# A change to a kernel

A Trainium2 kernel in raw Bass. Each change is traced through the code before it is run; then its result is given, and at the end why.

## The inputs

From the reference program:

~~~python
D_MODEL = 1024
BATCH = 1
SEQ = 256
DEPTH = 1
N_ATTN_HEADS = 8
HEAD_DIM = 64
D_ATTN = N_ATTN_HEADS * HEAD_DIM
ROT_DIM = HEAD_DIM // 4
ROPE_THETA = 500000.0
MOBA_BLOCK = 256
MOBA_TOPK = 3
MOBA_Q_CHUNK = 32
N_SSM_HEADS = 16
SSM_HEAD_DIM = 64
D_SSM = N_SSM_HEADS * SSM_HEAD_DIM
SSM_GROUPS = 2
SSM_HEADS_PER_GROUP = N_SSM_HEADS // SSM_GROUPS
D_STATE = 128
CONV_K = 4
SSD_CHUNK = 256
D_CONV = D_SSM + 2 * SSM_GROUPS * D_STATE
DT_MIN = 0.001
DT_MAX = 0.1
D_MIX = D_ATTN + D_SSM
D_IN_PROJ = 3 * D_ATTN + D_SSM + D_CONV + N_SSM_HEADS
SPLIT_POINTS = (D_ATTN, 2 * D_ATTN, 3 * D_ATTN, 3 * D_ATTN + D_SSM, 3 * D_ATTN + D_SSM + D_CONV)
D_FF = 2816
FFN_RESIDUAL_WEIGHT = 0.5
EPS = 1e-6
kernel_name = "hymba_moba_ssd_macaron_layer"
_drawn_inputs = setup_inputs
def setup_inputs(seed: int = 0) -> dict:
    key = jax.random.key(seed)
    ks = jax.random.split(key, 20)
    f32 = jnp.float32
    def normal(k, shape, scale):
        return jax.random.normal(k, shape, f32) * scale
    def gain(k, shape):
        return 1.0 + 0.02 * jax.random.normal(k, shape, f32)
    dt_init = jnp.exp(jax.random.uniform(ks[9], (DEPTH, N_SSM_HEADS), f32,
                                         math.log(DT_MIN), math.log(DT_MAX)))
    return {
        "x": normal(ks[0], (BATCH, SEQ, D_MODEL), 1.0),
        "ffn1_norm": gain(ks[1], (DEPTH, D_MODEL)),
        "ffn1_w1": normal(ks[2], (DEPTH, D_MODEL, D_FF), D_MODEL ** -0.5),
        "ffn1_w3": normal(ks[3], (DEPTH, D_MODEL, D_FF), D_MODEL ** -0.5),
        "ffn1_w2": normal(ks[4], (DEPTH, D_FF, D_MODEL), D_FF ** -0.5),
        "mix_norm": gain(ks[5], (DEPTH, D_MODEL)),
        "w_in": normal(ks[6], (DEPTH, D_MODEL, D_IN_PROJ), D_MODEL ** -0.5),
        "conv_w": normal(ks[7], (DEPTH, CONV_K, D_CONV), CONV_K ** -0.5),
        "conv_b": normal(ks[8], (DEPTH, D_CONV), 0.01),
        "dt_bias": dt_init + jnp.log(-jnp.expm1(-dt_init)),
        "A_log": jnp.log(jax.random.uniform(ks[10], (DEPTH, N_SSM_HEADS), f32, 1.0, 16.0)),
        "D_skip": 1.0 + 0.1 * jax.random.normal(ks[11], (DEPTH, N_SSM_HEADS), f32),
        "attn_out_norm": gain(ks[12], (DEPTH, D_ATTN)),
        "ssd_out_norm": gain(ks[13], (DEPTH, D_SSM)),
        "w_out": normal(ks[14], (DEPTH, D_MIX, D_MODEL), D_MIX ** -0.5),
        "ffn2_norm": gain(ks[15], (DEPTH, D_MODEL)),
        "ffn2_w1": normal(ks[16], (DEPTH, D_MODEL, D_FF), D_MODEL ** -0.5),
        "ffn2_w3": normal(ks[17], (DEPTH, D_MODEL, D_FF), D_MODEL ** -0.5),
        "ffn2_w2": normal(ks[18], (DEPTH, D_FF, D_MODEL), D_FF ** -0.5),
        "final_norm": gain(ks[19], (D_MODEL,)),
    }
def setup_inputs(seed=0):
    import zlib
    import numpy as np
    out = dict(_drawn_inputs(seed))
    spreads = {}
    factors = {'ffn1_norm': 4.797,
     'conv_b': 7.336,
     'attn_out_norm': 6.924,
     'ssd_out_norm': 4.88,
     'ffn2_norm': 8.0,
     'final_norm': 2.846}
    for name, (base, spread) in spreads.items():
        noise = np.random.default_rng([zlib.crc32(name.encode()), seed]).standard_normal(out[name].shape)
        drawn = base * np.exp(spread * noise) if base else spread * noise
        out[name] = jnp.asarray(drawn.astype(out[name].dtype))
    for name, factor in factors.items():
        out[name] = (out[name] * factor).astype(out[name].dtype)
    return out
~~~

## The kernel

This version passes the check below. Parts that the changes do not touch are left out, as marked.

~~~python
from contextlib import ExitStack
import numpy as np
import concourse.bass as bass
from concourse import mybir
P = 128
SEQ, D, F = 256, 1024, 2816
TT = SEQ // P
KD = D // P
HEADS, HD, ROT = 8, 64, 16
D_ATTN = HEADS * HD
SH, SP_, GROUPS = 16, 64, 2
D_SSM = SH * SP_
N_STATE, TAPS = 128, 4
D_CONV = D_SSM + 2 * GROUPS * N_STATE
D_IN = 3 * D_ATTN + D_SSM + D_CONV + SH
D_MIX = D_ATTN + D_SSM
CT = D_CONV // P
# ... lines 18 to 25 left out
CONV_ORDER = (8, 9, 10, 11, 0, 1, 2, 3, 4, 5, 6, 7)
CHUNKS = ("z0", "z1", "q", "k", "v")
M_CHUNK = {"z0": 0, "z1": 16, "q": 20, "k": 24, "v": 28}
M_CONV, M_OUT = 4, 32
CHUNK_COL = {"q": 0, "k": D_ATTN, "v": 2 * D_ATTN, "z0": 3 * D_ATTN, "z1": 3 * D_ATTN + 512}
OUT_ROWS = (4, 5, 6, 7, 8, 9, 10, 11, 0, 1, 2, 3)
MIX_HALVES = 12 + 4 * len(CHUNKS) + 12
MIX_UNITS = MIX_HALVES // 2
MIX_HALF0 = 6 * FI
FFN_UNIT0 = (0, MIX_UNIT0 + MIX_UNITS)
FFN_HALF0 = (0, MIX_HALF0 + MIX_HALVES)
# ... lines 37 to 50 left out
    return c
def build(nc, x_in, w1s, w3s, w2s, norms, w_in, conv_w, conv_b, dt_bias, A_log, D_skip,
          attn_norm, ssd_norm, w_out, consts, out):
    f32, f32r = mybir.dt.float32, mybir.dt.float32r
    ALU, ACT, AX = mybir.AluOpType, mybir.ActivationFunctionType, mybir.AxisListType
    with ExitStack() as ctx:
        def sb(name, shape, dtype=f32):
            return ctx.enter_context(nc.sbuf_tensor(name, shape, dtype))
        def sem(name):
            return ctx.enter_context(nc.semaphore(name))
        raw = sb("raw", [P, RAW_SLOTS, 2 * HALF])
        w_hi = sb("w_hi", [P, HALF_SLOTS, HALF], f32r)
        w_lo = sb("w_lo", [P, HALF_SLOTS, HALF], f32r)
        x = sb("x", [P, TT, D])
        hT_hi = sb("hT_hi", [P, 12, SEQ], f32r)
        hT_lo = sb("hT_lo", [P, 12, SEQ], f32r)
        normed = sb("normed", [P, TT, D_MIX])
        norm_w = sb("norm_w", [P, 2, D])
        mix_w = sb("mix_w", [P, D_MIX])
        cst = sb("cst", [P, C_END])
        ident_r = sb("ident_r", [P, P], f32r)
        mask_r = sb("mask_r", [P, P], f32r)
        small = sb("small", [P, 2, SH])
        conv_rows = sb("conv_rows", [(TAPS + 1) * CT, P])
        conv_p = sb("conv_p", [P, TAPS + 1, CT])
        wdt = sb("wdt", [P, KD, SH])
        wdt_hi = sb("wdt_hi", [P, KD, SH], f32r)
        wdt_lo = sb("wdt_lo", [P, KD, SH], f32r)
        sumsq = sb("sumsq", [P, 2, 10])
# ... lines 80 to 92 stand in the diff
        dts = sb("dts", [P, 8, TT, SH])
        csT_hi = sb("csT_hi", [SH, SEQ], f32r)
        csT_lo = sb("csT_lo", [SH, SEQ], f32r)
        cb = sb("cb", [P, GROUPS, 384])
        decay = sb("decay", [P, 2, 384])
        mix_m = sb("mix_m", [P, 2, 384])
        q_tok = sb("q_tok", [P, TT, D_ATTN])
        k_tok = sb("k_tok", [P, TT, D_ATTN])
        v_tok = sb("v_tok", [P, TT, D_ATTN])
        rot_t = sb("rot_t", [P, TT, HEADS, ROT])
        qT = sb("qT", [P, HEADS // 2, SEQ])
        kT = sb("kT", [P, HEADS // 2, SEQ])
        probs, probsT = decay, mix_m
        row_max = sb("row_max", [P, HEADS, TT])
        row_bias = sb("row_bias", [P, HEADS, TT])
        row_sum = sb("row_sum", [P, TT, HEADS])
        row_inv = sb("row_inv", [P, TT, HEADS])
        bank = ctx.enter_context(nc.psum_tensor("bank", [P, 8, 512], f32))
        G_BANK, U_BANK = 4, 5
        T_BANKS = (6, 7)
        ident, tri = cst[:, C_ID:C_ID + P], cst[:, C_TRI:C_TRI + SEQ]
        cos_t = cst[:, C_COS:C_COS + TT * ROT].rearrange("p (t r) -> p t r", t=TT)
        sin_t = cst[:, C_SIN:C_SIN + TT * ROT].rearrange("p (t r) -> p t r", t=TT)
        skip16, alog16 = (small[:, j, :] for j in range(2))
        x_loaded = [sem(f"x_loaded{t}") for t in range(TT)]
        first_loaded = [sem(f"first_loaded{k}") for k in range(3)]
        consts_loaded = sem("consts_loaded")
        params_loaded = sem("params_loaded")
        mix_w_loaded = sem("mix_w_loaded")
        norm_loaded = [sem(f"norm_loaded{n}") for n in range(4)]
        raw_loaded = [sem(f"raw_loaded{s}") for s in range(RAW_SLOTS)]
# ... lines 124 to 130 stand in the diff
        x_ready = sem("x_ready")
        sq_ready = sem("sq_ready")
        rstd_ready = sem("rstd_ready")
        pool_step = sem("pool_step")
        scaled = sem("scaled")
        transposed = sem("transposed")
        hT_hi_ready = sem("hT_hi_ready")
        hT_ready = sem("hT_ready")
        gate_done = sem("gate_done")
        up_done = sem("up_done")
        down_done = sem("down_done")
        silu_ready = sem("silu_ready")
        gu_ready = sem("gu_ready")
# ... lines 144 to 150 stand in the diff
        conv_p_ready = sem("conv_p_ready")
        dtT_done = sem("dtT_done")
        dtT_ready = sem("dtT_ready")
        dt_done = sem("dt_done")
        z0_first = sem("z0_first")
        dt_arg = sem("dt_arg")
        dt_exp = sem("dt_exp")
        a_ready = sem("a_ready")
        cs_done = sem("cs_done")
        cs_tok_ready = sem("cs_tok_ready")
        csT_done = sem("csT_done")
        csT_ready = sem("csT_ready")
        tap_ready = sem("tap_ready")
        taps_done = sem("taps_done")
        xbc_ready = sem("xbc_ready")
        cb_done = sem("cb_done")
        cb_ready = sem("cb_ready")
        xT_done = sem("xT_done")
        x_tok_ready = sem("x_tok_ready")
        skip_ready = sem("skip_ready")
        proj_out = sem("proj_out")
        bc_done = sem("bc_done")
        decay_ready = sem("decay_ready")
        m_ready = sem("m_ready")
        y_done = sem("y_done")
        y_added = sem("y_added")
        gated = sem("gated")
        rotated = sem("rotated")
# ... lines 179 to 212 left out
        def mix_load(eng, u):
            s = (MIX_UNIT0 + u) % RAW_SLOTS
            dst = raw[:, s, :]
            if by_columns(2 * u):
                c = 3 * D_ATTN + D_SSM + CONV_ORDER[2 * u - M_CONV] * P
# ... lines 218 to 229 left out
        def _(sp):
# ... lines 231 to 254 left out
            for t in range(TT):
                for c in range(2):
                    sp.wait_ge(final_ready, 2 * t + c + 1)
                    cols = slice(c * 512, (c + 1) * 512)
                    sp.dma_start(out[t * P:(t + 1) * P, cols], normed[:, t, cols]).then_inc(out_stored, 16)
            sp.wait_ge(out_stored, 16 * 2 * TT)
        @block.gpsimd
        def _(pool):
            steps = [0]
            def step(ins):
                steps[0] += 1
                ins.then_inc(pool_step, 1)
                pool.wait_ge(pool_step, steps[0])
            step(pool.memset(minus_half[:, :], -0.5))
            def rsqrt(order, col, width):
                pool.wait_ge(sq_ready, order)
                m = mean_sq[:, col:col + 1]
                if width == D:
                    step(pool.tensor_scalar(m, sumsq[:, 0, col:col + 1], sumsq[:, 1, col:col + 1], EPS, ALU.add, ALU.add))
                else:
                    step(pool.tensor_scalar(m, sumsq[:, 0, col:col + 1], 1.0 / width, EPS, ALU.mult, ALU.add))
                pool.tensor_tensor(rstd[:, col:col + 1], m, minus_half[:, :], ALU.pow).then_inc(rstd_ready, 1)
            def rotate(tok):
                v = tok[:, :, :].rearrange("p t (h d) -> p t h d", h=HEADS)
                for t in range(TT):
                    r = v[:, t, :, 0:ROT]
                    sn = sin_t[:, t, :].unsqueeze(1).to_broadcast([P, HEADS, ROT])
                    cs = cos_t[:, t, :].unsqueeze(1).to_broadcast([P, HEADS, ROT])
                    hr = ROT // 2
                    pool.tensor_tensor(rot_t[:, t, :, 0:hr], r[:, :, hr:ROT], sn[:, :, 0:hr], ALU.mult)
                    step(pool.tensor_tensor(rot_t[:, t, :, hr:ROT], r[:, :, 0:hr], sn[:, :, hr:ROT], ALU.mult))
                    step(pool.tensor_tensor(r, r, cs, ALU.mult))
                    pool.tensor_tensor(r, r, rot_t[:, t, :, :], ALU.add).then_inc(rotated, 1)
# ... lines 288 to 290 left out
            pool.dma_start(conv_rows[0:TAPS * CT, :], conv_w.rearrange("k (c p) -> (k c) p", p=P)).then_inc(params_loaded, 16)
            pool.dma_start(conv_rows[TAPS * CT:, :], conv_b.rearrange("(c p) -> c p", p=P)).then_inc(params_loaded, 16)
# ... lines 293 to 296 left out
            pool.dma_start(mix_w[:, 0:D_ATTN], attn_norm.partition_broadcast(P)).then_inc(mix_w_loaded, 16)
            pool.dma_start(mix_w[:, D_ATTN:], ssd_norm.partition_broadcast(P)).then_inc(mix_w_loaded, 16)
# ... lines 299 to 305 left out
            for t in range(TT):
                for j in range(2):
                    pool.wait_ge(x_tok_ready, 2 * j + t + 1)
                    pool.tensor_tensor(
                        normed[:, t, D_ATTN + j * 512:D_ATTN + (j + 1) * 512].rearrange("p (h d) -> p h d", d=SP_),
                        x_tok[:, t, j * 512:(j + 1) * 512].rearrange("p (h d) -> p h d", d=SP_),
                        skip16[:, 8 * j:8 * j + 8].unsqueeze(2).to_broadcast([P, 8, SP_]), ALU.mult).then_inc(skip_ready, 1)
# ... lines 313 to 318 left out
            rotate(k_tok)
# ... lines 320 to 327 left out
        def _(act):
            def split_hi(slot, src, loaded, count, columns):
                act.wait_ge(loaded, count)
                dst = w_hi[:, slot, :]
                act.activation(by_tile(dst) if columns else dst, src, ACT.Copy).then_inc(hi_ready, 1)
            def ffn_hi(n, i, odd, kind):
                _, slot, src = ffn_half(n, i, odd, kind)
                u0 = FFN_UNIT0[n] + kind
                split_hi(slot, src, raw_loaded[u0 % RAW_SLOTS], i * 16 + 16 * (u0 // RAW_SLOTS + 1), kind < 2)
            def first_hi(kind):
                _, slot, src = ffn_half(0, 0, 0, kind)
                split_hi(slot, src, first_loaded[kind], 16, kind < 2)
            def mix_hi(m):
                if HALF_SLOTS <= m < MIX_HALVES:
                    act.wait_ge(half_used, m - HALF_SLOTS + 1)
                _, slot, src = mix_half(m)
                u = MIX_UNIT0 + m // 2
                split_hi(slot, src, raw_loaded[u % RAW_SLOTS], 16 * (u // RAW_SLOTS + 1), by_columns(m))
            def square_x(n, t, c):
                if n:
                    act.wait_ge(x_ready, 4 * (n - 1) + 2 * t + c + 1)
                cols, r = slice(c * 512, (c + 1) * 512), 2 * (n % 2) + t
                act.activation(normed[:, t, cols], x[:, t, cols], ACT.Square, scale=D ** -0.5,
                               accum_out=sumsq[:, c, r:r + 1]).then_inc(sq_ready, 1)
            def hT_hi_part(count, bank_n, row, t):
                act.wait_ge(transposed, count)
                act.activation(hT_hi[:, row:row + 4, t * P:(t + 1) * P],
                               bank[:, bank_n, :].rearrange("p (k c) -> p k c", k=4), ACT.Copy).then_inc(hT_hi_ready, 1)
            def norm_hi(n, t):
                for j in range(2):
                    hT_hi_part(hT_count(n) + 2 * t + j + 1, T_BANKS[j], 4 * j, t)
# ... lines 359 to 365 stand in the diff
                i2, odd2 = (i, 1) if not odd else (i + 1, 0)
                ffn_hi(n, i2, odd2, 0)
                ffn_hi(n, i2, odd2, 1)
                gate(n, i, odd)
                if not (isinstance(i, int) and i + odd == 0):
                    act.wait_ge(down_done, (FT - 1) * n + 2 * i + odd)
                ffn_hi(n, i2, odd2, 2)
            def ffn_steps(n):
                ffn_step(n, 0, 0)
                ffn_step(n, 0, 1)
                with act.Fori(1, FI - 1) as i:
                    ffn_step(n, i, 0)
                    ffn_step(n, i, 1)
                ffn_step(n, FI - 1, 0)
            act.dma_start(norm_w[:, 0, :], norms[0].partition_broadcast(P)).then_inc(norm_loaded[0], 16)
            act.dma_start(cst[:, :], consts).then_inc(consts_loaded, 16)
            for t in range(TT):
# ... lines 383 to 390 stand in the diff
            ffn_steps(0)
            act.wait_ge(params_loaded, 16 * 6)
            act.activation(wdt_hi[:, :, :], wdt[:, :, :], ACT.Copy).then_inc(wdt_hi_ready, 1)
            act.activation(ident_r[:, :], ident, ACT.Copy).then_inc(consts_r, 1)
            act.activation(mask_r[:, :], cst[:, C_MASK:C_MASK + P], ACT.Copy).then_inc(consts_r, 1)
            act.wait_ge(conv_rows_T, 1)
            act.activation(conv_p[:, :, :], bank[:, 7, 0:(TAPS + 1) * CT].rearrange("p (k c) -> p k c", c=CT),
                           ACT.Copy).then_inc(conv_p_ready, 1)
            mix_hi(0)
            mix_hi(1)
            gate(0, FI - 1, 1)
            square_x(1, 0, 0)
            square_x(1, 0, 1)
            square_x(1, 1, 0)
            act.wait_ge(down_done, FT - 1)
            mix_hi(2)
            norm_hi(1, 0)
            square_x(1, 1, 1)
            mix_hi(3)
            norm_hi(1, 1)
            mix_hi(4)
            mix_hi(5)
            def chunk_out(c, t, func, dst):
                if c == "z0" and t == 0:
                    act.wait_ge(z0_first, 1)
                else:
                    act.wait_ge(half_used, M_CHUNK[c] + 4)
                act.activation(dst[:, t, :], bank[:, chunk_bank(c) + t, :], func).then_inc(proj_out, 1)
            def first_tap(j):
# ... lines 420 to 433 stand in the diff
                    act.activation(x_tok[:, t, j * 512:(j + 1) * 512], bank[:, 6 + t, :], ACT.Copy).then_inc(x_tok_ready, 1)
            def decay_exp(h):
                act.wait_ge(bc_done, h + 1)
                if h >= 2:
                    act.wait_ge(m_ready, 2 * (h - 1))
                for s, (a, b) in enumerate(((0, 256), (256, 384))):
                    act.activation(decay[:, h % 2, a:b], bank[:, 4 + h % 2, a:b], ACT.Exp,
                                   bias=dts[:, 7, s, h:h + 1]).then_inc(decay_ready, 1)
            def square_mix(col, first_col, count):
                for t in range(TT):
                    act.wait_ge(gated, count + t + 1)
                    act.activation(xbc[:, 2 * t:2 * t + 2, :],
                                   normed[:, t, first_col:first_col + 512].rearrange("p (a b) -> p a b", a=2), ACT.Square,
                                   accum_out=sumsq[:, 0, col + t:col + t + 1]).then_inc(sq_ready, 1)
            def qkT_out(dst, bank0, count):
                for t in range(TT):
                    act.wait_ge(qkT_done, count + t + 1)
                    act.activation(dst[:, :, t * P:(t + 1) * P], bank[:, bank0 + t, :].rearrange("p (k c) -> p k c", k=4),
                                   ACT.Copy).then_inc(qkT_ready, 1)
            def softmax_exp(h):
                act.wait_ge(max_ready, h + 1)
                if h >= 2:
                    act.wait_ge(probsT_done, h - 1)
                for t, (a, b) in enumerate(((0, 128), (128, 384))):
                    act.activation(probs[:, h % 2, a:b], bank[:, score_bank(h), a:b], ACT.Exp,
                                   bias=row_bias[:, h, t:t + 1], scale=HD ** -0.5,
                                   accum_out=row_sum[:, t, h:h + 1]).then_inc(probs_ready, 1)
            def probsT_out(h):
                act.wait_ge(probsT_done, h + 1)
                if h >= 2:
                    act.wait_ge(pv_done, h - 1)
                act.activation(probsT[:, h % 2, :], bank[:, score_bank(h) + 1, 0:384], ACT.Copy).then_inc(probsT_ready, 1)
            for t in range(TT):
                chunk_out("z0", t, ACT.Silu, z_silu[:, :, 0:512])
                if t == 0:
                    for m in (6, 7, 8):
                        mix_hi(m)
# ... lines 471 to 495 stand in the diff
                        chunk_out("z1", t, ACT.Silu, z_silu[:, :, 512:1024])
                if 20 <= m < 28:
                    decay_exp(2 * (m - 20))
                    decay_exp(2 * (m - 20) + 1)
# ... lines 500 to 512 stand in the diff
                if m == 30:
                    qkT_out(kT, 6, TT)
                    softmax_exp(0)
                    softmax_exp(1)
                if m == 31:
                    probsT_out(0)
                    probsT_out(1)
                    softmax_exp(2)
                    softmax_exp(3)
                if m == 32:
                    for t in range(TT):
                        chunk_out("v", t, ACT.Copy, v_tok)
                    probsT_out(2)
                    probsT_out(3)
                    for t in range(TT):
                        hT_hi_part(10 + t + 1, 2 + t, 0, t)
                    softmax_exp(4)
                if 33 <= m < 37:
                    probsT_out(m - 29)
                    if m < 36:
                        softmax_exp(m - 28)
                if m == 37:
                    square_mix(8, 0, 4)
                if m == 39:
                    for t in range(TT):
                        hT_hi_part(12 + t + 1, 4 + t, 4, t)
                if m == 40:
                    for kind in range(2):
# ... lines 541 to 544 left out
            norm_hi(2, 0)
# ... lines 546 to 548 left out
            norm_hi(2, 1)
# ... lines 550 to 555 left out
        def _(dve):
            steps = [0]
            def step(ins):
                steps[0] += 1
                ins.then_inc(dve_step, 1)
                dve.wait_ge(dve_step, steps[0])
# ... lines 562 to 569 left out
                split_lo(ffn_half(n, i, odd, kind), kind < 2)
            def mix_lo(m):
                split_lo(mix_half(m), by_columns(m))
            def update_x(n, t, c):
                dve.wait_ge(acc_ready, 4 * (n - 1) + 2 * t + c + 1)
                xs = x[:, t, c * 512:(c + 1) * 512]
                dve.scalar_tensor_tensor(xs, bank[:, 2 * t + c, :], 1.0 if n == 2 else 0.5, xs,
                                         ALU.mult, ALU.add).then_inc(x_ready, 1)
            def scale_x(n, t):
                if t == 0:
                    dve.wait_ge(norm_loaded[n], 16)
                dve.wait_ge(rstd_ready, (0, 2, 10, 12)[n] + t + 1)
                r = 2 * (n % 2) + t
                for c in range(2):
                    cols = slice(c * 512, (c + 1) * 512)
                    dve.scalar_tensor_tensor(normed[:, t, cols], x[:, t, cols], rstd[:, r:r + 1], norm_w[:, n % 2, cols],
                                             ALU.mult, ALU.mult).then_inc(final_ready if n == 3 else scaled, 1)
            def hT_lo_part(count, bank_n, row, t):
                dve.wait_ge(hT_hi_ready, count)
                part = slice(t * P, (t + 1) * P)
                dve.tensor_tensor(hT_lo[:, row:row + 4, part],
                                  bank[:, bank_n, :].rearrange("p (k c) -> p k c", k=4),
                                  hT_hi[:, row:row + 4, part].bitcast(f32), ALU.subtract).then_inc(hT_ready, 1)
            def norm_lo(n, t):
                for j in range(2):
                    hT_lo_part(hT_count(n) + 2 * t + j + 1, T_BANKS[j], 4 * j, t)
            def up(n, i, odd):
                f = FT * n + 2 * i + odd
                dve.wait_ge(up_done, f + 1)
# ... lines 599 to 605 stand in the diff
            def ffn_step(n, i, odd):
                i2, odd2 = (i, 1) if not odd else (i + 1, 0)
                ffn_lo(n, i2, odd2, 0)
                ffn_lo(n, i2, odd2, 1)
                up(n, i, odd)
                ffn_lo(n, i2, odd2, 2)
            def ffn_steps(n):
                ffn_step(n, 0, 0)
                ffn_step(n, 0, 1)
                with dve.Fori(1, FI - 1) as i:
                    ffn_step(n, i, 0)
                    ffn_step(n, i, 1)
                ffn_step(n, FI - 1, 0)
# ... lines 619 to 626 stand in the diff
            ffn_steps(0)
            dve.wait_ge(wdt_hi_ready, 1)
            dve.tensor_tensor(wdt_lo[:, :, :], wdt[:, :, :], wdt_hi[:, :, :].bitcast(f32),
                              ALU.subtract).then_inc(wdt_ready, 1)
            mix_lo(0)
            mix_lo(1)
            up(0, FI - 1, 1)
            update_x(1, 0, 0)
            update_x(1, 0, 1)
            update_x(1, 1, 0)
            scale_x(1, 0)
            update_x(1, 1, 1)
            mix_lo(2)
            norm_lo(1, 0)
            scale_x(1, 1)
            mix_lo(3)
# ... lines 643 to 649 stand in the diff
                dve.scalar_tensor_tensor(dts[:, 1, :, :], v, -1.0, v, ALU.mult, ALU.min).then_inc(dt_arg, 1)
            def softplus():
                dve.wait_ge(dt_exp, 1)
                step(dve.tensor_scalar(w, e, 2.0, None, ALU.add))
                step(dve.reciprocal(p, w))
                step(dve.tensor_tensor(e, e, p, ALU.mult))
                step(dve.tensor_tensor(w, e, e, ALU.mult))
                step(dve.tensor_scalar(p, w, 1.0 / 15, None, ALU.mult))
                for k in (13, 11, 9, 7, 5, 3):
                    step(dve.scalar_tensor_tensor(p, p, 1.0 / k, w, ALU.add, ALU.mult))
                step(dve.scalar_tensor_tensor(p, p, 1.0, e, ALU.add, ALU.mult))
                step(dve.tensor_scalar(v, v, 0.0, None, ALU.max))
                step(dve.scalar_tensor_tensor(dt, p, 2.0, v, ALU.mult, ALU.add))
                dve.wait_ge(neg_a_ready, 1)
                dve.scalar_tensor_tensor(w, dt, -1.0, dts[:, 3, 0, :].unsqueeze(1).to_broadcast([P, TT, SH]),
                                         ALU.mult, ALU.mult).then_inc(a_ready, 1)
            def cumsum_out():
                dve.wait_ge(cs_done, 1)
                dve.tensor_copy(cs, bank[:, 6, 0:TT * SH].rearrange("p (t h) -> p t h", t=TT)).then_inc(cs_tok_ready, 1)
                dve.wait_ge(cs_tok_ready, 1)
                step(dve.tensor_scalar(ncs, cs, -1.0, None, ALU.mult))
            def cumsum_T_out():
                dve.wait_ge(csT_done, 1)
# ... lines 673 to 689 stand in the diff
                    dve.wait_ge(cb_ready, 2)
                if h >= 2:
                    dve.wait_ge(y_done, h - 1)
                for s, (a, b) in enumerate(((0, 256), (256, 384))):
# ... lines 694 to 705 stand in the diff
                    dve.tensor_tensor(normed[:, t, cols], normed[:, t, cols], z_silu[:, t, 512 * g:512 * (g + 1)],
                                      ALU.mult).then_inc(gated, 1)
            def mix_scale(col, cols, count):
                dve.wait_ge(mix_w_loaded, 32)
                for t in range(TT):
                    dve.wait_ge(rstd_ready, count + t + 1)
                    dve.scalar_tensor_tensor(normed[:, t, cols], normed[:, t, cols], rstd[:, col + t:col + t + 1],
                                             mix_w[:, cols], ALU.mult, ALU.mult).then_inc(scaled, 1)
            def score_max(h):
                dve.wait_ge(scores_done, h + 1)
                dve.reduce_max(row_max[:, h, 0:1], bank[:, score_bank(h), 0:128], axis=AX.X)
                step(dve.reduce_max(row_max[:, h, 1:2], bank[:, score_bank(h), 128:384], axis=AX.X))
                dve.tensor_scalar(row_bias[:, h, :], row_max[:, h, :], -(HD ** -0.5), None, ALU.mult).then_inc(max_ready, 1)
            def attention_out():
                dve.wait_ge(probs_ready, 2 * HEADS)
                step(dve.reciprocal(row_inv[:, :, :], row_sum[:, :, :]))
                dve.wait_ge(pv_done, HEADS)
                for t in range(TT):
                    dve.tensor_tensor(normed[:, t, 0:D_ATTN].rearrange("p (h d) -> p h d", d=HD),
                                      bank[:, 6 + t, :].rearrange("p (h d) -> p h d", d=HD),
                                      row_inv[:, t, :].unsqueeze(2).to_broadcast([P, HEADS, HD]), ALU.mult).then_inc(gated, 1)
            for m in (6, 7, 8):
# ... lines 728 to 742 stand in the diff
                    weigh(2 * (m - 20) + 1)
                if m == 24:
                    ssd_gate(0)
                if m == 26:
                    mix_scale(4, slice(D_ATTN, D_ATTN + 512), 4)
                if m == 28:
                    for t in range(TT):
                        hT_lo_part(8 + t + 1, t, 8, t)
                    ssd_gate(1)
                if m == 30:
                    mix_scale(6, slice(D_ATTN + 512, D_MIX), 6)
                    score_max(0)
                    score_max(1)
                if m == 31:
                    score_max(2)
                    score_max(3)
                if m == 32:
                    for t in range(TT):
                        hT_lo_part(10 + t + 1, 2 + t, 0, t)
                    score_max(4)
                if 33 <= m < 36:
                    score_max(m - 28)
                if m == 37:
                    attention_out()
                if m == 38:
                    mix_scale(8, slice(0, D_ATTN), 8)
                if m == 39:
                    for t in range(TT):
# ... lines 771 to 778 left out
            norm_lo(2, 0)
# ... lines 780 to 782 left out
            norm_lo(2, 1)
# ... lines 784 to 792 left out
        def _(pe):
# ... lines 794 to 801 left out
            def tok(t):
                return slice(t * P, (t + 1) * P)
            def columns_product(slot, dst, part=slice(0, SEQ)):
# ... lines 805 to 819 left out
            def gate_up(n, i, odd):
                f = FT * n + 2 * i + odd
                for kind, dst, done, free in ((0, G_BANK, gate_done, silu_ready), (1, U_BANK, up_done, gu_ready)):
# ... lines 823 to 826 left out
                    columns_product(slot, bank[:, dst, :]).then_inc(done, 1)
            def ffn(n):
                norm_transposes(2 * n, 0)
                for t in range(TT):
                    pe.wait_ge(hT_ready, hT_count(2 * n) + 2 * t + 2)
                    for kind, dst, done in ((0, G_BANK, gate_done), (1, U_BANK, up_done)):
# ... lines 833 to 838 left out
                        if t == TT - 1:
                            last.then_inc(done, 1)
# ... lines 841 to 851 left out
                if n == 0:
                    pe.wait_ge(params_loaded, 16 * 6)
                    pe.transpose(bank[:, 7, 0:(TAPS + 1) * CT], conv_rows[:, :],
                                 cst[0:(TAPS + 1) * CT, C_ID:C_ID + (TAPS + 1) * CT]).then_inc(conv_rows_T, 1)
# ... lines 856 to 883 left out
            def dt_product():
                pe.wait_ge(wdt_ready, 1)
                for k in range(KD):
                    last = three(bank[0:SH, 7, 0:SEQ], (wdt_hi[:, k, :], wdt_lo[:, k, :]), hT(k, slice(0, SEQ)),
# ... lines 888 to 894 left out
            def conv_half(j):
                pe.wait_ge(half_ready, MIX_HALF0 + M_CONV + j + 1)
                if j >= 4:
                    pe.wait_ge(taps_done, j - 3)
                if j in (2, 3):
                    pe.wait_ge(proj_out, j - 1)
                columns_product(mix_half(M_CONV + j)[1], bank[:, conv_bank(j), :]).then_inc(half_used, 1)
            def cumsum():
                pe.wait_ge(a_ready, 1)
                a = dts[:, 4, :, :]
# ... lines 905 to 907 left out
            def cumsum_T():
                pe.wait_ge(cs_tok_ready, 1)
                for t in range(TT):
                    last = pe.transpose(bank[0:SH, 7, tok(t)], dts[:, 1, t, :], ident)
                last.then_inc(csT_done, 1)
            def cb_products():
                pe.wait_ge(xbc_ready, 4)
                for g in range(GROUPS):
                    b, c = xbc[:, 8 + g, :], xbc[:, 10 + g, :]
                    pe.matmul(bank[:, 4 + g, 0:SEQ], b[:, 0:P], c, start=True, stop=True)
                    pe.matmul(bank[:, 4 + g, SEQ:SEQ + P], b[:, P:SEQ], c[:, P:SEQ], start=True, stop=True).then_inc(cb_done, 1)
            def x_transposes(j):
                pe.wait_ge(xbc_ready, 4 + 4 * (j + 1))
# ... lines 921 to 924 left out
                for t in range(TT):
                    for k in range(4):
                        last = pe.transpose(bank[:, 6 + t, k * P:(k + 1) * P], xbc[:, 4 * j + k, tok(t)], ident)
# ... lines 928 to 949 left out
            def chunk_half(m):
                pe.wait_ge(half_ready, MIX_HALF0 + m + 1)
                if m == M_CHUNK["z1"]:
                    pe.wait_ge(taps_done, 10)
                if m == M_CHUNK["q"]:
                    pe.wait_ge(taps_done, 12)
# ... lines 956 to 980 left out
            def ssd_out(h):
# ... lines 982 to 986 left out
                m, c, o = mix_m[:, h % 2, :], slice(h * SP_, (h + 1) * SP_), slice((h % 8) * SP_, (h % 8 + 1) * SP_)
# ... lines 988 to 1002 left out
            def scores(h):
                r, p, b = slice(HD * (h % 2), HD * (h % 2 + 1)), h // 2, bank[:, score_bank(h), :]
# ... lines 1005 to 1024 left out
            def pv(h):
# ... lines 1026 to 1028 left out
                pt, c = probsT[:, h % 2, :], slice(h * HD, (h + 1) * HD)
# ... lines 1030 to 1037 left out
                pe.wait_ge(half_ready, MIX_HALF0 + M_OUT + j + 1)
                if j == 0:
                    pe.wait_ge(proj_out, 10)
                    pe.wait_ge(hT_ready, 10)
                if j == 4:
                    pe.wait_ge(hT_ready, 12)
                for t in range(TT):
                    if j == 0 and t == 1:
                        pe.wait_ge(hT_ready, 12)
                    for c in range(2):
                        last = out_part(j, t, c)
                last.then_inc(half_used, 1)
            def out_attention():
                pe.wait_ge(hT_ready, 14)
                for t in range(TT):
                    for c in range(2):
                        for j in range(8, 12):
                            if t == 0 and c == 0:
                                pe.wait_ge(half_ready, MIX_HALF0 + M_OUT + j + 1)
                            last = out_part(j, t, c)
                        last.then_inc(acc_ready, 1)
            first_chunk()
            dt_product()
            for m in range(M_CONV, M_OUT + 8):
                if m < M_CONV + CT:
                    conv_half(m - M_CONV)
                elif m < M_OUT:
                    chunk_half(m)
                else:
# ... lines 1067 to 1081 stand in the diff
                    decay_args(1)
                if 20 <= m < 28:
                    for h in (2 * (m - 20), 2 * (m - 20) + 1):
                        ssd_out(h)
                        if h + 2 < SH:
                            decay_args(h + 2)
                if m == 27:
                    mix_transposes(8, D_ATTN, (0, 1), [(proj_out, 6)])
                if m == 28:
                    qk_transposes(q_tok, 4, 2)
                if m == 29:
                    pe.wait_ge(y_added, 4)
                    qk_transposes(k_tok, 6, 4)
                    scores(0)
                    scores(1)
                if m == 30:
                    probs_transposes(0)
                    probs_transposes(1)
                    scores(2)
                    scores(3)
                if m == 31:
                    pv(0)
                    pv(1)
                    probs_transposes(2)
                    probs_transposes(3)
                    scores(4)
                    mix_transposes(10, D_ATTN + 512, (2, 3), [(probsT_ready, 4)])
                if m == 32:
                    pv(2)
# ... lines 1111 to 1132 left out
def conv_bank(j):
    return (j + 2) % 4
# ... lines 1135 to 1160 left out
~~~

## The check

Each version is built for the chip and then run in the instruction-level simulator with its race detector on. The run must end, and the outputs must be finite and agree with the reference within bounds. A version can fail by a data race, a semaphore race, a deadlock, NaN or inf, wrong values, a read of memory that it has not written, or a refusal by the build. The simulator fills memory that was never written with NaN and refuses most reads of bytes that still belong to an earlier tile. The race detector takes semaphore waits and drains, with what follows from them, as order. Queue order serves between TensorE's matmuls and transposes, except in the row-tile case below; on another engine it does not order a compute instruction's write after an earlier compute instruction's read, whatever the distance. It also counts as data races, when nothing orders them, two engines on one PSUM bank and 32-partition quadrant, reads included; two matmuls from different row tiles of one tiling mode into one bank and quadrant; and two Pool instructions in which different Q7 cores both read or both write the same 16 partitions, the cores being counted from each operand's start partition. A wait on an engine's compute instruction covers its earlier compute instructions. Most reads of SBUF or PSUM bytes last written under another tensor's name are refused, padding included.

## Change 1, to the kernel above

~~~diff
--- before.py
+++ after.py
@@ -80,13 +80,13 @@
         mean_sq = sb("mean_sq", [P, 10])
         rstd = sb("rstd", [P, 10])
         minus_half = sb("minus_half", [P, 1])
-        silu_g = sb("silu_g", [P, SEQ])
         gu = sb("gu", [P, SEQ])
         gu_hi = sb("gu_hi", [P, 2, SEQ], f32r)
         gu_lo = sb("gu_lo", [P, 2, SEQ], f32r)
         bias_col = sb("bias_col", [SH, 1])
         dtT = sb("dtT", [SH, SEQ])
-        conv_acc = sb("conv_acc", [P, 2, SEQ])
+        conv_acc = sb("conv_acc", [P, 4, SEQ])
+        silu_g = conv_acc[:, 0, :]
         xbc = sb("xbc", [P, CT, SEQ])
         x_tok = sb("x_tok", [P, TT, D_SSM])
         z_silu = sb("z_silu", [P, TT, D_SSM])
@@ -124,7 +124,6 @@
         hi_ready = sem("hi_ready")
         half_ready = sem("half_ready")
         half_used = sem("half_used")
-        half_const = sem("half_const")
         consts_r = sem("consts_r")
         wdt_hi_ready = sem("wdt_hi_ready")
         wdt_ready = sem("wdt_ready")
@@ -144,7 +143,6 @@
         gu_hi_ready = sem("gu_hi_ready")
         gu_split = sem("gu_split")
         acc_ready = sem("acc_ready")
-        act_step = sem("act_step")
         dve_step = sem("dve_step")
         neg_a_ready = sem("neg_a_ready")
         conv_rows_T = sem("conv_rows_T")
@@ -359,7 +357,7 @@
             def gate(n, i, odd):
                 f = FT * n + 2 * i + odd
                 act.wait_ge(gate_done, f + 1)
-                act.activation(silu_g[:, :], bank[:, G_BANK, 0:SEQ], ACT.Silu).then_inc(silu_ready, 1)
+                act.activation(silu_g, bank[:, G_BANK, 0:SEQ], ACT.Silu).then_inc(silu_ready, 1)
                 act.wait_ge(gu_ready, f + 1)
                 act.activation(gu_hi[:, odd, :], gu[:, :], ACT.Copy).then_inc(gu_hi_ready, 1)
             def ffn_step(n, i, odd):
@@ -383,8 +381,8 @@
                 act.wait_ge(x_loaded[t], 16)
                 for c in range(2):
                     square_x(0, t, c)
+            norm_hi(0, 0)
             first_hi(0)
-            norm_hi(0, 0)
             first_hi(1)
             norm_hi(0, 1)
             first_hi(2)
@@ -420,14 +418,14 @@
                 act.wait_ge(half_used, M_CONV + j + 1)
                 if j == 0:
                     act.wait_ge(conv_p_ready, 1)
-                if j >= 2:
-                    act.wait_ge(xbc_ready, j - 1)
+                if j >= 4:
+                    act.wait_ge(xbc_ready, j - 3)
                 c = CONV_ORDER[j]
-                act.activation(conv_acc[:, j % 2, :], bank[:, conv_bank(j), 0:SEQ], ACT.Identity,
+                act.activation(conv_acc[:, j % 4, :], bank[:, conv_bank(j), 0:SEQ], ACT.Identity,
                                bias=conv_p[:, TAPS, c:c + 1], scale=conv_p[:, TAPS - 1, c:c + 1]).then_inc(tap_ready, 1)
             def conv_silu(j):
                 act.wait_ge(taps_done, j + 1)
-                act.activation(xbc[:, CONV_ORDER[j], :], conv_acc[:, j % 2, :], ACT.Silu).then_inc(xbc_ready, 1)
+                act.activation(xbc[:, CONV_ORDER[j], :], conv_acc[:, j % 4, :], ACT.Silu).then_inc(xbc_ready, 1)
             def x_tok_out(j):
                 for t in range(TT):
                     act.wait_ge(xT_done, TT * j + t + 1)
@@ -471,25 +469,23 @@
             act.wait_ge(dtT_done, 1)
             act.activation(dtT[:, :], bank[0:SH, 7, 0:SEQ], ACT.Identity, bias=bias_col[:, :]).then_inc(dtT_ready, 1)
             for m in range(5, MIX_HALVES):
-                if m + 4 < MIX_HALVES:
-                    if m < 17 or m > 19:
-                        mix_hi(m + 4)
                 if m < 17:
                     first_tap(m - 5)
-                    if m == 5:
-                        act.wait_ge(dt_arg, 1)
-                        act.activation(dts[:, 2, :, :], dts[:, 1, :, :], ACT.Exp).then_inc(dt_exp, 1)
-                        act.activation(dts[:, 3, 0, :], alog16, ACT.Exp).then_inc(neg_a_ready, 1)
-                    conv_silu(m - 5)
-                if m == 11:
+                if m == 6:
+                    act.wait_ge(dt_arg, 1)
+                    act.activation(dts[:, 2, :, :], dts[:, 1, :, :], ACT.Exp).then_inc(dt_exp, 1)
+                    act.activation(dts[:, 3, 0, :], alog16, ACT.Exp).then_inc(neg_a_ready, 1)
+                if 7 <= m < 19:
+                    conv_silu(m - 7)
+                if m == 13:
                     for g in range(GROUPS):
                         act.wait_ge(cb_done, g + 1)
                         act.activation(cb[:, g, :], bank[:, 4 + g, 0:384], ACT.Copy).then_inc(cb_ready, 1)
-                if m == 16:
+                if m == 17:
                     x_tok_out(0)
-                if m in (17, 18, 19):
+                if m + 4 < MIX_HALVES:
                     mix_hi(m + 4)
-                if m == 18:
+                if m == 19:
                     x_tok_out(1)
                 if m == 20:
                     for t in range(TT):
@@ -500,13 +496,13 @@
                 if m == 24:
                     for t in range(TT):
                         chunk_out("q", t, ACT.Copy, q_tok)
-                if m == 26:
+                if m == 25:
                     square_mix(4, D_ATTN, 0)
                 if m == 28:
                     for t in range(TT):
+                        chunk_out("k", t, ACT.Copy, k_tok)
+                    for t in range(TT):
                         hT_hi_part(8 + t + 1, t, 8, t)
-                    for t in range(TT):
-                        chunk_out("k", t, ACT.Copy, k_tok)
                 if m == 29:
                     qkT_out(qT, 4, 0)
                     square_mix(6, D_ATTN + 512, 2)
@@ -599,7 +595,7 @@
                 dve.wait_ge(silu_ready, f + 1)
                 if not (isinstance(f, int) and f == 0):
                     dve.wait_ge(gu_split, f)
-                dve.tensor_tensor(gu[:, :], bank[:, U_BANK, 0:SEQ], silu_g[:, :], ALU.mult).then_inc(gu_ready, 1)
+                dve.tensor_tensor(gu[:, :], bank[:, U_BANK, 0:SEQ], silu_g, ALU.mult).then_inc(gu_ready, 1)
                 dve.wait_ge(gu_hi_ready, f + 1)
                 dve.tensor_tensor(gu_lo[:, odd, :], gu[:, :], gu_hi[:, odd, :].bitcast(f32),
                                   ALU.subtract).then_inc(gu_split, 1)
@@ -619,8 +615,8 @@
             for t in range(TT):
                 dve.wait_ge(x_loaded[t], 16)
                 scale_x(0, t)
+            norm_lo(0, 0)
             ffn_lo(0, 0, 0, 0)
-            norm_lo(0, 0)
             ffn_lo(0, 0, 0, 1)
             norm_lo(0, 1)
             ffn_lo(0, 0, 0, 2)
@@ -643,7 +639,7 @@
             norm_lo(1, 1)
             mix_lo(4)
             mix_lo(5)
-            v, e, z, w, p, dt, cs, ncs = (dts[:, j, :, :] for j in (0, 2, 3, 4, 5, 6, 1, 7))
+            v, e, w, p, dt, cs, ncs = (dts[:, j, :, :] for j in (0, 2, 4, 5, 6, 1, 7))
             def softplus_argument():
                 dve.wait_ge(dt_done, 1)
                 step(dve.tensor_copy(v, bank[:, 6, 0:TT * SH].rearrange("p (t h) -> p t h", t=TT)))
@@ -673,17 +669,21 @@
                 step(dve.tensor_copy(csT_hi[:, :], bank[0:SH, 7, 0:SEQ]))
                 dve.tensor_tensor(csT_lo[:, :], bank[0:SH, 7, 0:SEQ], csT_hi[:, :].bitcast(f32),
                                   ALU.subtract).then_inc(csT_ready, 1)
-            def conv_taps(j):
-                dve.wait_ge(tap_ready, j + 1)
-                acc, u, c = conv_acc[:, j % 2, :], bank[:, conv_bank(j), :], CONV_ORDER[j]
+            def conv_taps(j0):
+                dve.wait_ge(tap_ready, j0 + 2)
                 for s in (1, 2, 3):
-                    ins = dve.scalar_tensor_tensor(acc[:, s:SEQ], u[:, 0:SEQ - s],
-                                                   conv_p[:, TAPS - 1 - s, c:c + 1], acc[:, s:SEQ],
-                                                   ALU.mult, ALU.add)
-                    if s < 3:
-                        step(ins)
-                    else:
-                        ins.then_inc(taps_done, 1)
+                    for j in (j0, j0 + 1):
+                        acc, u, c = conv_acc[:, j % 4, :], bank[:, conv_bank(j), :], CONV_ORDER[j]
+                        if s > 1:
+                            dve.wait_ge(dve_step, steps[0] - 1)
+                        ins = dve.scalar_tensor_tensor(acc[:, s:SEQ], u[:, 0:SEQ - s],
+                                                       conv_p[:, TAPS - 1 - s, c:c + 1], acc[:, s:SEQ],
+                                                       ALU.mult, ALU.add)
+                        if s < 3:
+                            steps[0] += 1
+                            ins.then_inc(dve_step, 1)
+                        else:
+                            ins.then_inc(taps_done, 1)
             def weigh(h):
                 g = h // 8
                 if h == 0:
@@ -694,12 +694,14 @@
                     dve.wait_ge(decay_ready, 2 * h + s + 1)
                     dve.scalar_tensor_tensor(mix_m[:, h % 2, a:b], cb[:, g, a:b], dts[:, 6, s, h:h + 1],
                                              decay[:, h % 2, a:b], ALU.mult, ALU.mult).then_inc(m_ready, 1)
-            def ssd_gate(g):
+            def ssd_add(g):
                 cols = slice(D_ATTN + 512 * g, D_ATTN + 512 * (g + 1))
                 dve.wait_ge(y_done, 8 * (g + 1))
                 dve.wait_ge(skip_ready, 4)
                 for t in range(TT):
                     dve.tensor_tensor(normed[:, t, cols], bank[:, 6 + t, :], normed[:, t, cols], ALU.add).then_inc(y_added, 1)
+            def ssd_gate(g):
+                cols = slice(D_ATTN + 512 * g, D_ATTN + 512 * (g + 1))
                 for t in range(TT):
                     dve.wait_ge(y_added, 2 * g + t + 1)
                     dve.wait_ge(proj_out, 2 * (g + 1))
@@ -728,15 +730,17 @@
                 mix_lo(m)
             softplus_argument()
             for m in range(5, MIX_HALVES):
+                if m in (24, 28):
+                    ssd_add(m // 4 - 6)
                 if m + 4 < MIX_HALVES:
                     mix_lo(m + 4)
-                if m < 17:
-                    conv_taps(m - 5)
-                if m == 6:
+                if m < 18 and m % 2 == 0:
+                    conv_taps(m - 6)
+                if m == 7:
                     softplus()
-                if m == 8:
+                if m == 11:
                     cumsum_out()
-                if m == 10:
+                if m == 13:
                     cumsum_T_out()
                 if 20 <= m < 28:
                     weigh(2 * (m - 20))
@@ -1067,15 +1071,14 @@
                     out_half(m - M_OUT)
                 if m == 4:
                     dt_transposes()
-                if m == 8:
+                if m == 10:
                     cumsum()
-                if m == 9:
+                if m == 12:
                     cumsum_T()
-                if m == 10:
                     cb_products()
-                if m == 15:
+                if m == 16:
                     x_transposes(0)
-                if m == 17:
+                if m == 18:
                     x_transposes(1)
                 if m == 19:
                     decay_args(0)
~~~

### Trace

1. Diff in order.
 - Buffers: `silu_g` becomes `conv_acc[:, 0, :]`; `conv_acc` grows from 2 to 4 rows of 256 fp32.
 - Semaphores `half_const` and `act_step` go.
 - `gate` and `up` use the `silu_g` view.
 - ACT and DVE prologues: `norm_hi(0, 0)` / `norm_lo(0, 0)` go ahead of the first weight split.
 - `first_tap`/`conv_silu`: index `j % 4`, wait `xbc_ready` j-3.
 - ACT mix loop: `mix_hi(m + 4)` later, `conv_silu` two trips later, `cb` copy at 13, `x_tok_out` at 17 and 19, dt exp at 6.
 - ACT `square_mix(4)` at 25; k output before `hT_hi_part`.
 - `z` dropped from the dts views.
 - `conv_taps(j0)` runs two conv tiles interleaved, using `dve_step`.
 - `ssd_gate` split into `ssd_add` and `ssd_gate`.
 - DVE and PE schedules shifted.

2. Space: one 1 KiB `silu_g` goes and two 1 KiB rows come, so the net is +1 KiB per partition. The total cannot be formed from the printed lines, and growth is small.

3. Can `silu_g` collide with the conv rows? The last FFN1 `gate(0, FI - 1, 1)` ends with `act.wait_ge(gu_ready, f + 1)`, so DVE's read of row 0 is complete before ACT issues `first_tap(0)`. Later, FFN2 writes row 0 after `conv_silu(8)` read it on ACT. `x_transposes(1)` waits for `xbc_ready` 12 on PE, and the FFN2 `gate_done` comes from later PE work, so the wait on `gate_done` carries that order. Both views belong to the tensor `conv_acc`, so the name agrees.

4. Prologue: ACT runs `norm_hi(0, 0)`, `first_hi(0)`, `first_hi(1)`; DVE mirrors it. The order of `hi_ready` increments among halves is unchanged, and `norm_hi` depends on transposes of x rather than on weights. No cycle shows.

5. `conv_acc` row reuse: `first_tap(4)` at m=9 writes row 0 and waits `xbc_ready` 1, that is `conv_silu(0)` at m=7. `first_tap(11)` at m=16 writes row 3 and waits for 8, that is `conv_silu(7)` at m=14. Both producers were issued earlier on ACT, so the rows are free and the wait can be met.

6. PSUM bank reuse: `conv_half(4)` writes bank 2, as `conv_half(0)` did, after `taps_done` 1; `conv_half(11)` waits 8. The increments for j0 and j0+1 are made in that order, so the counts name the right tiles, and the DVE tap reads follow the ACT tap reads through `tap_ready` j0+2.

7. Inside `conv_taps(j0)`, by hand, with n the value of `steps[0]` on entry:
 - s=1, j0: no wait; steps becomes n+1. s=1, j0+1: steps n+2.
 - s=2, j0: waits `steps[0] - 1` = n+1, which is its own s=1; steps n+3.
 - s=2, j0+1: waits n+2, its own s=1; steps n+4.
 - s=3, j0: waits n+3, its own s=2. This takes the `else` branch: `ins.then_inc(taps_done, 1)`, and `steps[0]` stays n+4.
 - s=3, j0+1: waits `steps[0] - 1` = n+3 again. Its own s=2 is increment n+4.

8. Does anything else order the s=3 instruction of j0+1 after its s=2? The wait for n+3 covers DVE work up to s=2 of j0 only. Between them lies s=3 of j0, which increments `taps_done`, and DVE does not wait on that. The `tap_ready` wait is before all six instructions. So for j=1, row 1: s=2 reads and writes `acc[:, 2:256]`, and s=3 reads and writes `acc[:, 3:256]`, with nothing waiting for the first. It recurs for j0 = 0, 2, 4, 6, 8, 10, always on the odd tile.

9. Does queue order or the intervening instruction close it? The Trainium skill's Vector engine page says that the drain does not make a same-engine read after write safe; it also reports that one intervening DVE op removed the stale data in its measurement. So the values may well come out right. The check, however, takes only semaphore waits and drains as order off TensorE, and s=3 overwrites elements that s=2 reads: a write after an earlier read, which the DVE queue does not order at any distance. This stands as a data race on `conv_acc`.

10. Does the run get that far? DVE at m=6 does `mix_lo(10)`, which needs ACT's `mix_hi(10)` at the end of its m=6. Before it ACT needs `first_tap(1)` (PE m=5) and `dt_arg`, produced by `softplus_argument()` before the DVE loop. DVE then waits `tap_ready` 2, already issued. So the first pair is reached.

11. Remaining schedule, ACT/DVE/PE:
 - ACT m=7 `conv_silu(0)` needs `taps_done` 1 from DVE m=6. DVE m=7 `softplus()` needs ACT m=6.
 - PE m=10 `cumsum()` needs `a_ready` from DVE m=7; DVE m=11 takes it.
 - PE m=12 `cumsum_T()` needs DVE m=11; `cb_products()` needs `xbc_ready` 4 from ACT m=10; ACT m=13 and DVE m=13 consume them.
 - `x_transposes(0)` at PE m=16 needs `xbc_ready` 8, ACT m=14. Bank 7's reader `cumsum_T_out` at DVE m=13 precedes `conv_taps(8)` at m=14, and `chunk_half(16)` waits `taps_done` 10, which covers it.
 - `x_transposes(1)` at m=18 needs ACT m=18; `x_tok_out(1)` at ACT m=19 follows.
 - The `cb` reads of banks 4 and 5 at ACT m=13 precede `conv_silu(11)`, whose count PE awaits before `decay_args(0)`.
 None of these makes a cycle; the body of `decay_args` is left out.

12. `ssd_add(0)` at DVE m=24 needs `y_done` 8, from PE m=23, with `weigh(7)` issued at DVE m=23. `ssd_add(1)` at m=28 needs `y_done` 16 from PE m=27; the transposes queued there need `mix_scale(4)` at DVE m=26, whose squares ACT issues at m=25 after `ssd_gate(0)` at DVE m=24. `ssd_gate` still waits for `y_added`, so each in-place product follows its sum. These close.

13. Removed names: no printed line uses `half_const`, `act_step` or `z` afterwards; left-out lines cannot be judged.

14. Weighing: the only fault found is the s=3 tap of the odd tile, waiting on n+3 where its producer is n+4. It is present on every schedule and is met at the first `conv_taps(0)`. The forecast is a data race reported between two Vector instructions on `conv_acc`.

Verdict before the run: it fails with a data race (chance of passing: 7 in 100).

### Result

The version failed with a data race.

~~~text
RaceCondition: Single-core race (core 0)
READ(conv_acc) without proper synchronization with prior op WRITE(conv_acc) which is DVE instruction #148, but this READ is only synchronized with DVE instructions through #147.
Prior Instruction I-1081 : DVE TensorScalarPtr wait:S[dve_step]>=3 out=[dt.float32@conv_acc_set+258:[[1024, 128], [1, 254]]] in=[dt.float32@bank_set+1536:[[4096, 128], [1, 254]], dt.float32@conv_p_set+21:[[60, 128], [1, 1]], dt.float32@conv_acc_set+258:[[1024, 128], [1, 254]]] op0=AluOpType.mult reverse0=False op1=AluOpType.add reverse1=False apply_transpose=False is_tensor_scalar_addr=False is_scalar_tensor_tensor=True is_tensor_tensor_scan=False negate_second_output=False  update:S[dve_step]++1
Current Instruction I-1085 : DVE TensorScalarPtr wait:S[dve_step]>=4 out=[dt.float32@conv_acc_set+259:[[1024, 128], [1, 253]]] in=[dt.float32@bank_set+1536:[[4096, 128], [1, 253]], dt.float32@conv_p_set+9:[[60, 128], [1, 1]], dt.float32@conv_acc_set+259:[[1024, 128], [1, 253]]] op0=AluOpType.mult reverse0=False op1=AluOpType.add reverse1=False apply_transpose=False is_tensor_scalar_addr=False is_scalar_tensor_tensor=True is_tensor_tensor_scan=False negate_second_output=False  update:S[taps_done]++1
~~~

## Trying a fix

Steps 7 and 8 found this fault. The message is its first pair, with n = 1: I-1081 waits for 3 and is increment 5, while I-1085 waits for 4. The third tap of the odd tile must wait for `steps[0]`, because the even third tap adds no step.

~~~diff
--- before.py
+++ after.py
@@ -676,5 +676,5 @@
                         acc, u, c = conv_acc[:, j % 4, :], bank[:, conv_bank(j), :], CONV_ORDER[j]
                         if s > 1:
-                            dve.wait_ge(dve_step, steps[0] - 1)
+                            dve.wait_ge(dve_step, steps[0] - (s == 2 or j == j0))
                         ins = dve.scalar_tensor_tensor(acc[:, s:SEQ], u[:, 0:SEQ - s],
                                                        conv_p[:, TAPS - 1 - s, c:c + 1], acc[:, s:SEQ],
~~~

The waits in a pair become n+1, n+2, n+3 and n+4, each the increment of the same tile's preceding tap. All four increments are issued before the last wait, so it can be met, and no count or space changes. The remaining risk is a later fault that the first race hid, in the shifted schedules or in the omitted bodies that wait on shared PSUM banks. The traced orders close, so a pass is likely. Chance of passing: 83 in 100.

The patched version passed the check.

The pass confirms that the one wait was the fault and that, in the simulator, the shifted schedules and omitted bodies hid no second one; the patched version was not run on a chip. The patch cures the fault: only the odd tile's last wait rises, to its own producer's increment, so no extra order is added. The interleaving stays, nothing else of the change is given up, and the one line serves all six pairs.

## Why change 1 failed

The deciding rule comes from the check: queue order on the Vector engine is not order, so each tap needs a wait that covers the same tile's preceding tap. Before the change, `step(ins)` waited for the full count after each of the first two taps. The Trainium skill's Vector engine page measured that one intervening DVE op removed the stale read. Here the s=3 tap of j0 intervenes, so likely only the checker objects; this pair on a chip is not run.

The trace in hindsight. The forecast was right. Step 7 decided it by recounting the waits, and step 8 named the odd tile and its row. Step 9 put weight on the overwrite of elements that s=2 reads; the message reports the read after the write, which step 8 also covers. The result settles step 10: the run does reach the first pair. The patched version's pass settles the doubts about left-out lines in steps 11 and 13 for the simulator only.

To carry over. When dependent Vector instructions of two tiles are interleaved under one counting semaphore, write out every increment and wait, above all in the last round where some instructions increment another semaphore and a "count minus one" wait stops advancing.
